# A change to a kernel

A Trainium2 kernel in Tile. Each change is traced through the code before it is run; then its result is given, and at the end why.

## The inputs

From the reference program:

~~~python
D_MODEL = 2048
BATCH = 1
SEQ = 256
DEPTH = 2
ATT_HEAD_DIM = 64
ATT_SLOTS = 8
DILATION_PAIRS = ((128, 1), (512, 4), (2048, 16))
N_DIL = len(DILATION_PAIRS)
ATT_HEADS = ATT_SLOTS * N_DIL
ATT_WIDTH = ATT_HEADS * ATT_HEAD_DIM
ATT_OUT = ATT_SLOTS * ATT_HEAD_DIM
SSD_HEAD_DIM = 64
SSD_INNER = D_MODEL // 2
SSD_HEADS = SSD_INNER // SSD_HEAD_DIM
SSD_GROUPS = 2
SSD_HPG = SSD_HEADS // SSD_GROUPS
SSD_STATE = 128
SSD_CONV = 5
SSD_CHUNK = 128
CONV_CH = SSD_INNER + 2 * SSD_GROUPS * SSD_STATE
POOL_WINDOWS = (2, 4, 8, 16)
POOL_GROUP = D_MODEL // 16
POOL_WIDTH = POOL_GROUP * len(POOL_WINDOWS)
MIX_WIDTH = ATT_OUT + SSD_INNER + POOL_WIDTH
IN_SIZES = (ATT_WIDTH, ATT_WIDTH, ATT_WIDTH, SSD_INNER, CONV_CH, 2 * SSD_HEADS, POOL_WIDTH)
IN_WIDTH = sum(IN_SIZES)
D_FF = -(-8 * D_MODEL // (3 * 256)) * 256
RMS_EPS = 1e-6
NEG_INF = -1e30
kernel_name = "hybrid_dilated_ssd_pool_encoder"
_drawn_inputs = setup_inputs
def setup_inputs(seed: int = 0) -> dict:
    key = jax.random.key(seed)
    ks = jax.random.split(key, 20)
    f32 = jnp.float32
    nrm = lambda k, shape, scale: jax.random.normal(k, shape, f32) * scale
    dt0 = jnp.exp(jax.random.uniform(ks[6], (DEPTH, 2, SSD_HEADS), f32) * (math.log(0.1) - math.log(0.001))
                  + math.log(0.001))
    return {
        "x": nrm(ks[0], (BATCH, SEQ, D_MODEL), 1.0),
        "norm1_w": 1.0 + nrm(ks[1], (DEPTH, D_MODEL), 0.02),
        "w_in": nrm(ks[2], (DEPTH, D_MODEL, IN_WIDTH), D_MODEL ** -0.5),
        "conv_w": nrm(ks[3], (DEPTH, SSD_CONV, CONV_CH), SSD_CONV ** -0.5),
        "conv_b": nrm(ks[4], (DEPTH, CONV_CH), 0.02),
        "dt_bias": dt0 + jnp.log(-jnp.expm1(-dt0)),
        "a_log": jnp.log(jax.random.uniform(ks[7], (DEPTH, 2, SSD_HEADS), f32, 1.0, 16.0)),
        "d_skip": 1.0 + nrm(ks[8], (DEPTH, SSD_HEADS), 0.02),
        "ssd_norm_w": 1.0 + nrm(ks[9], (DEPTH, SSD_INNER), 0.02),
        "pool_w": nrm(ks[10], (DEPTH, len(POOL_WINDOWS), POOL_GROUP, POOL_GROUP), POOL_GROUP ** -0.5),
        "pool_scale": 1.0 + nrm(ks[11], (DEPTH, POOL_WIDTH), 0.02),
        "w_out": nrm(ks[12], (DEPTH, MIX_WIDTH, D_MODEL), MIX_WIDTH ** -0.5),
        "norm2_w": 1.0 + nrm(ks[13], (DEPTH, D_MODEL), 0.02),
        "w_gate": nrm(ks[14], (DEPTH, D_MODEL, D_FF), D_MODEL ** -0.5),
        "w_up": nrm(ks[15], (DEPTH, D_MODEL, D_FF), D_MODEL ** -0.5),
        "w_down": nrm(ks[16], (DEPTH, D_FF, D_MODEL), D_FF ** -0.5),
        "final_norm_w": 1.0 + nrm(ks[17], (D_MODEL,), 0.02),
    }
def setup_inputs(seed=0):
    import zlib
    import numpy as np
    out = dict(_drawn_inputs(seed))
    spreads = {}
    factors = {'d_skip': 6.145,
     'ssd_norm_w': 3.456,
     'pool_scale': 5.417,
     'norm2_w': 3.356,
     'final_norm_w': 2.826}
    for name, (base, spread) in spreads.items():
        noise = np.random.default_rng([zlib.crc32(name.encode()), seed]).standard_normal(out[name].shape)
        drawn = base * np.exp(spread * noise) if base else spread * noise
        out[name] = __import__('jax').numpy.asarray(drawn.astype(out[name].dtype))
    for name, factor in factors.items():
        out[name] = (out[name] * factor).astype(out[name].dtype)
    return out
~~~

## The kernel

This version passes the check below.

~~~python
from contextlib import ExitStack
import numpy as np
import concourse.bass as bass
import concourse.tile as tile
from concourse import mybir
F32 = mybir.dt.float32
F32R = mybir.dt.float32r
AF = mybir.ActivationFunctionType
ALU = mybir.AluOpType
L = 2
T = 256
KT = 16
D = 2048
DFF = 5632
PARTS = (4, 4, 3)
ATT = 1536
INNER = 1024
EPS = 1e-6
SLOT_D = [2.0 ** (-(s + 1) / 3.0) for s in range(8)]
GROUP_C = [2.0 ** (-8.0 * g / 3.0) for g in range(3)]
P_N1, P_N2, P_CW, P_CB, P_SN, P_PS, P_DT, P_NUM = 0, 16, 32, 92, 104, 112, 116, 118
C_U, C_ONE, C_LW, C_ID, C_QS, C_NUM = 0, 128, 256, 384, 512, 516
LEAD = 3
RAW_AHEAD = 2
HELD = 2
HEADS_AT = 6
CONV_ORDER = (8, 9, 10, 11, 0, 1, 2, 3, 4, 5, 6, 7)
MIX_ATT = (8, 9, 10, 14)
MIX_POOL = (15, 13, 12, 11)
def trunk(ctx, tc, xT, xin, wall, par, fin, dsk, plw, cst, dtab, rcnt, out):
    nc = tc.nc
    PE, ACT, DVE, POOL = nc.tensor, nc.scalar, nc.vector, nc.gpsimd
    const = ctx.enter_context(tc.tile_pool(name="const", bufs=1))
    xres = ctx.enter_context(tc.tile_pool(name="xres", bufs=2))
    rawp = ctx.enter_context(tc.tile_pool(name="rawp", bufs=3))
    hlp = ctx.enter_context(tc.tile_pool(name="hlp", bufs=LEAD + 2))
    s2 = ctx.enter_context(tc.tile_pool(name="s2", bufs=38))
    s1 = ctx.enter_context(tc.tile_pool(name="s1", bufs=10))
    pp = ctx.enter_context(tc.tile_pool(name="pp", bufs=4))
    ep = ctx.enter_context(tc.tile_pool(name="ep", bufs=8))
    sm = ctx.enter_context(tc.tile_pool(name="sm", bufs=2))
    accp = ctx.enter_context(tc.tile_pool(name="accp", bufs=4, space=bass.MemoryType.PSUM))
    auxp = ctx.enter_context(tc.tile_pool(name="auxp", bufs=4, space=bass.MemoryType.PSUM))
    drp = ctx.enter_context(tc.tile_pool(name="drp", bufs=2, space=bass.MemoryType.DRAM))
    ctx.enter_context(tc.manual_schedule())
    def t2(name, dt=F32):
        return s2.tile([128, 512], dt, tag="t2", name=name)
    def t1(name, dt=F32):
        return s1.tile([128, 256], dt, tag="t1", name=name)
    def t3(name, dt=F32):
        return ep.tile([128, 3, T], dt, tag="e", name=name)
    def bank(name):
        return auxp.tile([128, 512], F32, tag="aux", name=name)
    units = []
    off = 0
    def add(kind, l, j, n=KT, **kw):
        nonlocal off
        w = n * 128
        units.append(dict(kind=kind, l=l, j=j, n=n, w=w, src=wall[off:off + 128 * w].rearrange("(p w) -> p w", p=128), **kw))
        off += 128 * w
    def build_units():
        for l in range(L):
            for j in range(8):
                add("z", l, j, q=j % 4, nq=4)
            add("dt", l, 0)
            for j in CONV_ORDER:
                add("xbc", l, j)
            for j in range(12):
                add("v", l, j, q=j % 4, nq=4)
            for j in range(24):
                add("qk", l, j)
            for j in (3, 2, 1, 0):
                add("u", l, j)
            for n in range(HELD):
                for q in range(3):
                    add("out", l, n, q=q, nq=4)
            for n in range(HELD):
                add("out", l, n, q=3, nq=4)
            for n in range(HELD, 4):
                for q in range(4):
                    add("out", l, n, q=q, nq=4)
            f0 = 0
            for p, nf in enumerate(PARTS):
                for f in range(f0, f0 + nf):
                    for kind in ("gate", "up"):
                        for q in range(4):
                            add(kind, l, f, q=q, nq=4)
                for n in range(4):
                    for q in range(nf):
                        add("down", l, n, q=q, nq=nf, part=p, f0=f0)
                f0 += nf
    build_units()
    NU = len(units)
    raw = {}
    halves = {}
    def load(i):
        if i < NU:
            u = units[i]
            raw[i] = rawp.tile([128, 2048], F32, tag="raw", name="raw")[:, :u["w"]]
            if i == 0:
                for c in range(0, 2048, 512):
                    nc.sync.dma_start(raw[i][:, c:c + 512], u["src"][:, c:c + 512])
            else:
                nc.sync.dma_start(raw[i], u["src"])
    def prep(hx):
        i, h = divmod(hx, 2)
        if i >= NU:
            return
        n = units[i]["n"]
        s = slice(0, (n + 1) // 2 * 128) if h == 0 else slice((n + 1) // 2 * 128, n * 128)
        w = s.stop - s.start
        hi = hlp.tile([128, 1024], F32R, tag="hi", name="whi")[:, :w]
        lo = hlp.tile([128, 1024], F32R, tag="lo", name="wlo")[:, :w]
        q = 512 if i == 0 else 1024
        for c in range(0, w, q):
            e = min(c + q, w)
            r = raw[i][:, s.start + c:s.start + e]
            ACT.copy(hi[:, c:e], r)
            DVE.tensor_tensor(lo[:, c:e], r, hi[:, c:e].bitcast(F32), op=ALU.subtract)
        halves[hx] = (hi, lo)
    xs = [xres.tile([128, D], F32, tag="xs", name="xs") for _ in range(2)]
    xt = {}
    def x_load(k):
        for kk in range(k, k + 4, 2):
            t = t2("xt")
            nc.sync.dma_start(t.rearrange("p (a b) -> p a b", a=2), xT[:, kk:kk + 2])
            xt[kk], xt[kk + 1] = t[:, :T], t[:, T:]
    epst = const.tile([128, 1], F32, name="epst")
    DVE.memset(epst, EPS)
    warm = const.tile([128, 1], F32, name="warm")
    ACT.activation(warm, epst, AF.Square)
    pr = const.tile([128, L, P_NUM], F32, name="pr")
    nc.sync.dma_start(pr, par)
    for i in range(RAW_AHEAD):
        x_load(4 * i)
        load(i)
    cs = const.tile([128, C_NUM], F32, name="cs")
    ds = const.tile([128, L, 16], F32, name="ds")
    dtb = const.tile([128, 2, 512], F32, name="dtb")
    def const_load(n):
        if n == 0:
            nc.sync.dma_start(cs, cst)
        elif n == 12:
            for c in range(2):
                nc.sync.dma_start(xs[c], xin[c])
        elif n == 4:
            nc.gpsimd.dma_start(ds, dsk.partition_broadcast(128))
            nc.sync.dma_start(dtb, dtab)
    triU = cs[:, C_U:C_U + 128]
    triL = cs[:, C_LW:C_LW + 128]
    ones = cs[:, C_ONE:C_ONE + 128]
    ident = cs[:, C_ID:C_ID + 128]
    st = {}
    def xpair(k, l, off, v=None):
        if k == 0:
            st["xp"] = [None] * KT
        t = t2("xp", F32R)
        v = xt[k] if v is None else v
        w = pr[:, l, off + k:off + k + 1]
        ACT.activation(t[:, :T], v, AF.Copy, scale=w)
        DVE.scalar_tensor_tensor(t[:, T:], v, w, t[:, :T].bitcast(F32), op0=ALU.mult, op1=ALU.subtract)
        st["xp"][k] = t
    def residual(n, accs):
        for c in range(2):
            x = xs[c][:, n * 512:n * 512 + 512]
            DVE.tensor_tensor(x, x, accs[c], op=ALU.add)
    def squares(n):
        if n == 0:
            st["ssq"] = sm.tile([128, 8], F32, name="ssq", bufs=1)
        for c in range(2):
            q = t2("sq")
            ACT.activation(q, xs[c][:, n * 512:n * 512 + 512], AF.Square, accum_out=st["ssq"][:, c * 4 + n:c * 4 + n + 1])
    def xtrans_feat(n, l, off, half):
        p = bank("xf")
        for b in range(2):
            f = (4 * n + 2 * half + b) * 128
            for c in range(2):
                PE.transpose(p[:, b * T + c * 128:b * T + c * 128 + 128], xs[c][:, f:f + 128], ident)
                yield
        for b in range(2):
            xpair(4 * n + 2 * half + b, l, off, p[:, b * T:b * T + T])
    def rstd_cols():
        r = sm.tile([128, T + 4], F32, name="rbc", bufs=1)
        q = r[:, T:T + 2]
        DVE.tensor_reduce(q, st["ssq"].rearrange("p (c n) -> p c n", c=2), axis=mybir.AxisListType.X, op=ALU.add)
        ACT.activation(q, q, AF.Sqrt, scale=1.0 / D, bias=epst)
        DVE.reciprocal(q, q)
        st["r"] = r
    def rstd_rows():
        r = st["r"]
        p = bank("rr")
        for c in range(2):
            PE.matmul(p[:, c * 128:c * 128 + 128], lhsT=r[:, T + c:T + c + 1].to_broadcast([128, 128]), rhs=ident,
                      start=True, stop=True)
            yield
        ACT.copy(r[:, :T], p[:, :T])
    def rstd_parity():
        r = st["r"]
        p = bank("rp")
        for c in range(2):
            PE.matmul(p[:, c:c + 1], lhsT=r[:, c:T:2], rhs=ident[:, :1], start=True, stop=True)
            yield
        DVE.tensor_copy(r[:, T + 2:T + 4], p[:, :2])
    def sqacc(k):
        if k == 0:
            st["sa"] = t1("sa")
            ACT.activation(st["sa"], xt[0], AF.Square)
        else:
            q = t1("sq")
            ACT.activation(q, xt[k], AF.Square)
            (DVE if k == KT - 1 else POOL).tensor_tensor(st["sa"], st["sa"], q, op=ALU.add)
    def stats_pe():
        p = bank("ss")
        sa = st["sa"]
        PE.matmul(p[:, :T], lhsT=ones, rhs=sa, start=True, stop=True)
        for c in range(2):
            PE.matmul(p[:, T + c:T + c + 1], lhsT=sa[:, c * 128:(c + 1) * 128], rhs=ones[:, :1],
                      start=True, stop=True)
            PE.matmul(p[:, T + 2 + c:T + 3 + c], lhsT=sa[:, c::2], rhs=ones[:, :1], start=True, stop=True)
        r = sm.tile([128, T + 4], F32, name="rbc", bufs=1)
        ACT.activation(r, p[:, :T + 4], AF.Sqrt, scale=1.0 / D, bias=epst)
        DVE.reciprocal(r, r)
        st["r"] = r
    def comb(acc, name="cd"):
        c = t1("cc")
        ACT.copy(c, acc[:, T:])
        d = t1(name)
        DVE.tensor_tensor(d, acc[:, :T], c, op=ALU.add)
        return d
    def weights(i, k):
        nh = (units[i]["n"] + 1) // 2
        hi, lo = halves[2 * i + k // nh]
        c = slice((k % nh) * 128, (k % nh) * 128 + 128)
        return hi[:, c], lo[:, c]
    def mm_tile(acc, w, rhs, first, last):
        hi, lo = w
        if not last:
            PE.matmul(acc, lhsT=hi, rhs=rhs, start=first, stop=False)
            side_slot()
        PE.matmul(acc[:, T:], lhsT=lo, rhs=rhs[:, :T], start=False, stop=False)
        side_slot()
        if last:
            PE.matmul(acc, lhsT=hi, rhs=rhs, start=False, stop=True)
    def mm_feature(i, operand, n, mid):
        acc = accp.tile([128, 512], F32, tag="acc", name="acc")
        for k in range(n):
            mid(k)
            mm_tile(acc, weights(i, k), operand(k), k == 0, k == n - 1)
        del halves[2 * i], halves[2 * i + 1]
        return acc
    def mm_token(i, operand, parity, mid):
        u = units[i]
        q, nq = u["q"], u["nq"]
        key = u["kind"], u["j"] if u["kind"] not in ("z", "v") else u["j"] // 4
        if q == 0:
            st["tacc", key] = [accp.tile([128, 512], F32, tag="acc", name="acc") for _ in range(2)]
        accs = st["tacc", key]
        for kk in range(4):
            for k in range(4 * kk, 4 * kk + 4):
                mid(k)
            hi, lo = halves[2 * i + kk // 2]
            s = slice((kk % 2) * 512, (kk % 2) * 512 + 512)
            xk = operand(4 * q + kk)
            for c in range(2):
                if parity:
                    xh, xl = xk[:, c:T:2], xk[:, T + c:2 * T:2]
                else:
                    xh, xl = xk[:, c * 128:c * 128 + 128], xk[:, T + c * 128:T + c * 128 + 128]
                a = accs[c]
                first, last = (q == 0 and kk == 0), (q == nq - 1 and kk == 3)
                PE.matmul(a, lhsT=xh, rhs=hi[:, s], start=first, stop=False)
                PE.matmul(a, lhsT=xh, rhs=lo[:, s], start=False, stop=False)
                side_slot()
                PE.matmul(a, lhsT=xl, rhs=hi[:, s], start=False, stop=last)
                side_slot()
        del halves[2 * i], halves[2 * i + 1]
        return st.pop(("tacc", key)) if q == nq - 1 else None
    sched = {}
    def at(step, fn, *a, pos=6):
        sched.setdefault(step, []).append((pos, fn, a))
    active = []
    def run_side(step, k):
        todo = [t for t in sched.get(step, []) if t[0] == k]
        if todo:
            sched[step] = [t for t in sched[step] if t[0] != k]
            if not sched[step]:
                del sched[step]
        for _, fn, a in todo:
            g = fn(*a)
            if g is not None:
                active.append(g)
    def side_slot():
        if active:
            try:
                next(active[0])
            except StopIteration:
                active.pop(0)
                side_slot()
    def side_flush():
        while active:
            side_slot()
    def dt_evac(l, acc):
        S = st["ssd"]
        r = st["r"]
        c = t1("dc")
        ACT.copy(c[:32], acc[:32, T:])
        ta, tb = t3("dta"), t3("dtb")
        x, w, u = (ta[:, n] for n in range(3))
        ln, e, da = (tb[:, n] for n in range(3))
        DVE.tensor_tensor(x[:32], acc[:32, :T], c[:32], op=ALU.add)
        DVE.tensor_tensor(x[:32], x[:32], r[:32, :T], op=ALU.mult)
        DVE.tensor_scalar(x[:32], x[:32], pr[:32, l, P_DT:P_DT + 1], None, op0=ALU.add)
        DVE.scalar_tensor_tensor(w[:32], x[:32], -1.0, x[:32], op0=ALU.mult, op1=ALU.min)
        S.update(xv=x, w=w, u=u, ln=ln, ev=e, da=da)
    def dt_exp(l):
        S = st["ssd"]
        w = S["w"]
        ACT.activation(w[:32], w[:32], AF.Exp)
        ea = sm.tile([128, 1], F32, name="ea")
        ACT.activation(ea[:32], pr[:32, l, P_DT + 1:P_DT + 2], AF.Exp)
        S["ea"] = ea
    def dt_ln():
        S = st["ssd"]
        u, ln = S["u"], S["ln"]
        DVE.tensor_scalar(u[:32], S["w"][:32], 1.0, None, op0=ALU.add)
        ACT.activation(ln[:32], u[:32], AF.Ln)
    def dt_fin():
        S = st["ssd"]
        x, w, u, ea, ln, e, da = (S.pop(n) for n in ("xv", "w", "u", "ea", "ln", "ev", "da"))
        DVE.tensor_scalar(e[:32], u[:32], -1.0, None, op0=ALU.add)
        DVE.tensor_tensor(e[:32], w[:32], e[:32], op=ALU.subtract)
        DVE.reciprocal(u[:32], u[:32])
        DVE.tensor_tensor(e[:32], e[:32], u[:32], op=ALU.mult)
        DVE.tensor_tensor(e[:32], e[:32], ln[:32], op=ALU.add)
        dt = w
        DVE.scalar_tensor_tensor(dt[:32], x[:32], 0.0, e[:32], op0=ALU.max, op1=ALU.add)
        DVE.tensor_scalar(da[:32], dt[:32], ea[:32], -1.0, op0=ALU.mult, op1=ALU.mult)
        S["dt"], S["da"] = dt, da
    def dt_cols():
        S = st["ssd"]
        p = bank("dtp")
        for n, src in enumerate((S["dt"], S["da"])):
            for c in range(2):
                o = (2 * n + c) * 32
                PE.transpose(p[:, o:o + 32], src[:32, c * 128:(c + 1) * 128], ident[:32, :32])
                yield
        dc = sm.tile([128, 4, 32], F32, name="dcol")
        DVE.tensor_copy(dc, p[:, :128].rearrange("p (a b) -> p a b", a=4))
        S["dcol"] = dc
        del S["dt"], S["da"]
    def cumsums():
        S = st["ssd"]
        dc = S["dcol"]
        p = bank("cum")
        for c in range(2):
            a = dc[:, 2 + c]
            PE.matmul(p[:, c * 32:c * 32 + 16], lhsT=triU, rhs=a[:, :16], start=True, stop=True)
            yield
            PE.matmul(p[:, c * 32 + 16:c * 32 + 32], lhsT=triL, rhs=a[:, 16:], start=True, stop=True)
            yield
        PE.matmul(p[:, 64:80], lhsT=ones, rhs=dc[:, 2, :16], start=True, stop=True)
        yield
        PE.matmul(p[:, 80:96], lhsT=ones, rhs=dc[:, 3, 16:], start=True, stop=True)
        yield
        q = bank("cumr")
        for c in range(2):
            a = dc[:, 2 + c]
            PE.matmul(q[:16, c * 128:c * 128 + 128], lhsT=a[:, :16], rhs=triU, start=True, stop=True)
            yield
            PE.matmul(q[:16, T + c * 128:T + c * 128 + 128], lhsT=a[:, 16:], rhs=triL, start=True, stop=True)
            yield
        ac = sm.tile([128, 2, 32], F32, name="acol")
        DVE.tensor_copy(ac, p[:, :64].rearrange("p (a b) -> p a b", a=2))
        nb = sm.tile([128, 32], F32, name="nbias")
        DVE.tensor_tensor(nb[:, :16], p[:, 64:80], ac[:, 0, :16], op=ALU.subtract)
        DVE.tensor_tensor(nb[:, 16:], p[:, 80:96], ac[:, 1, 16:], op=ALU.subtract)
        rows = t2("rows")
        ACT.copy(rows[:16], q[:16])
        dr = drp.tile([16, 512], F32, name="rowd")
        nc.gpsimd.dma_start(dr, rows[:16])
        S.update(ac=ac, nb=nb, dr=dr)
    def conv(l, j, acc):
        S = st["ssd"]
        d = comb(acc)
        pad = pp.tile([128, 272], F32, tag="pad", name="pad")
        POOL.memset(pad[:, 0:2], 0.0)
        POOL.memset(pad[:, T + 2:T + 4], 0.0)
        POOL.tensor_tensor(pad[:, 2:T + 2], d, st["r"][:, :T], op=ALU.mult)
        S["pad", j] = pad
    def conv_tap0(l, j):
        S = st["ssd"]
        a = t1("cv")
        w = P_CW + 5 * j
        ACT.activation(a, S["pad", j][:, 0:T], AF.Copy, scale=pr[:, l, w:w + 1])
        S["cv", j] = a
    def conv_taps(l, j):
        S = st["ssd"]
        pad, a = S.pop(("pad", j)), S["cv", j]
        w = P_CW + 5 * j
        for m in range(1, 5):
            DVE.scalar_tensor_tensor(a, pad[:, m:m + T], pr[:, l, w + m:w + m + 1], a, op0=ALU.mult, op1=ALU.add)
    def conv_silu(l, j):
        S = st["ssd"]
        if j < 8:
            o = t1("xf")
            S["xf", j] = o
        else:
            g = (j - 8) % 2
            if j < 10:
                S["bc", g] = t2("bc")
            o = S["bc", g][:, (j - 8) // 2 * T:(j - 8) // 2 * T + T]
        ACT.activation(o, S.pop(("cv", j)), AF.Silu, bias=pr[:, l, P_CB + j:P_CB + j + 1])
    def cb(g):
        S = st["ssd"]
        bc = S.pop(("bc", g))
        p = bank("cb")
        for c in range(2):
            PE.matmul(p[:, c * T:(c + 1) * T], lhsT=bc[:, c * 128:(c + 1) * 128], rhs=bc[:, T:], start=True, stop=True)
            yield
        m = t2("cbm")
        m2 = t1("cbm2")
        DVE.tensor_tensor(m[:, :T], p[:, :T], cs[:, C_U:C_U + T], op=ALU.mult)
        DVE.tensor_tensor(m[:, T:T + 128], p[:, T + 128:], triU, op=ALU.mult)
        DVE.tensor_tensor(m[:, T + 128:], p[:, :128], triL, op=ALU.mult)
        DVE.tensor_tensor(m2, p[:, T:], cs[:, C_ONE:C_ONE + T], op=ALU.mult)
        S["cb", g] = (m, m2)
    def xtrans(j):
        S = st["ssd"]
        xf = S.pop(("xf", j))
        g = j // 4
        if j % 4 == 0:
            for c in range(2):
                S["x", c, g] = t2("xs")
        p = bank("xt")
        for c in range(2):
            PE.transpose(p[:, c * 128:(c + 1) * 128], xf[:, c * 128:(c + 1) * 128], ident)
            yield
        o = (j % 4) * 128
        ACT.copy(S["x", 0, g][:, o:o + 128], p[:, :128])
        DVE.tensor_copy(S["x", 1, g][:, o:o + 128], p[:, 128:256])
    def row_load(h):
        S = st["ssd"]
        t = t2("rowb")
        nc.gpsimd.dma_start(t, S["dr"][h].partition_broadcast(128))
        S["row", h] = t
    def decay(h):
        S = st["ssd"]
        row = S.pop(("row", h))
        e = t3("e").rearrange("p a (c b) -> p (a c) b", c=2)
        ac = S["ac"]
        f, b = h, 16 + h
        POOL.tensor_scalar(e[:, 0], row[:, 0:128], ac[:, 0, f:f + 1], 0.0, op0=ALU.subtract, op1=ALU.min)
        POOL.tensor_scalar(e[:, 2], row[:, 128:256], ac[:, 1, f:f + 1], 0.0, op0=ALU.subtract, op1=ALU.min)
        POOL.tensor_scalar(e[:, 3], row[:, 256:384], ac[:, 0, b:b + 1], 0.0, op0=ALU.subtract, op1=ALU.min)
        POOL.tensor_scalar(e[:, 5], row[:, 384:512], ac[:, 1, b:b + 1], 0.0, op0=ALU.subtract, op1=ALU.min)
        S["e", h] = (e, row)
    def decay_exp(h):
        S = st["ssd"]
        e, row = S["e", h]
        nb = S["nb"]
        f, b = h, 16 + h
        ACT.activation(e[:, 1], row[:, 128:256], AF.Exp, bias=nb[:, f:f + 1])
        ACT.activation(e[:, 4], row[:, 256:384], AF.Exp, bias=nb[:, b:b + 1])
        for o in (0, 3):
            v = e[:, o:o + 3:2]
            ACT.activation(v, v, AF.Exp)
        S["e", h] = e
    def gmat(h):
        S = st["ssd"]
        e = S["e", h]
        m, m2 = S["cb", h // 8]
        dc = S["dcol"]
        f, b = h, 16 + h
        def stt(o, s, msk):
            DVE.scalar_tensor_tensor(o, o, s, msk, op0=ALU.mult, op1=ALU.mult)
        ef = e.rearrange("p a b -> p (a b)")
        stt(ef[:, 0:256], dc[:, 0, f:f + 1], m[:, 0:256])
        stt(ef[:, 256:384], dc[:, 1, f:f + 1], m[:, 256:384])
        stt(ef[:, 384:512], dc[:, 0, b:b + 1], m[:, 384:512])
        stt(ef[:, 512:768], dc[:, 1, b:b + 1], m2)
        DVE.tensor_tensor(e[:, 0:3:2], e[:, 0:3:2], e[:, 3:6:2], op=ALU.add)
    def ymm(h):
        S = st["ssd"]
        e = S.pop(("e", h))
        g, hh = divmod(h, 8)
        if hh == 0:
            S["y", g] = [bank("y") for _ in range(2)]
        s = slice(hh * 64, hh * 64 + 64)
        x0, x1 = S["x", 0, g][:, s], S["x", 1, g][:, s]
        for c, (b0, b1) in enumerate(((0, 4), (1, 2))):
            y = S["y", g][c]
            PE.matmul(y[:, s], lhsT=e[:, b0], rhs=x0, start=True, stop=False)
            yield
            PE.matmul(y[:, s], lhsT=e[:, b1], rhs=x1, start=False, stop=True)
            yield
    def z_evac(g, accs):
        S = st["ssd"]
        for c in range(2):
            z = t2("zs")
            ACT.activation(z, accs[c], AF.Silu, scale=st["r"][:, T + c:T + c + 1])
            S["z", c, g] = z
    def gate_skip(l, g):
        S = st["ssd"]
        for c in range(2):
            x = S["x", c, g].rearrange("p (h e) -> p h e", h=8)
            POOL.tensor_tensor(x, x, ds[:, l, g * 8:g * 8 + 8].to_broadcast([128, 8, 64]), op=ALU.mult)
    def gate_mul(g):
        S = st["ssd"]
        ss = S["ss", g] = sm.tile([128, 2], F32, name="yss")
        for c in range(2):
            x, z = S.pop(("x", c, g)), S["z", c, g]
            DVE.tensor_tensor(x, S["y", g][c], x, op=ALU.add)
            DVE.tensor_tensor(z, z, x, op=ALU.mult)
            ACT.activation(x, z, AF.Square, accum_out=ss[:, c:c + 1])
        S.pop(("y", g))
    def gate_norm(g):
        S = st["ssd"]
        q = sm.tile([128, 2], F32, name="ysq")
        ACT.activation(q, S.pop(("ss", g)), AF.Sqrt, scale=1.0 / 512, bias=epst)
        rr = sm.tile([128, 2], F32, name="yr")
        DVE.reciprocal(rr, q)
        for c in range(2):
            z = S["z", c, g]
            DVE.tensor_scalar(z, z, rr[:, c:c + 1], None, op0=ALU.mult)
    def gate2(l, g, half):
        S = st["ssd"]
        p = bank("yt")
        for b in range(2):
            o = (2 * half + b) * 128
            for c in range(2):
                PE.transpose(p[:, b * T + c * 128:b * T + c * 128 + 128], S["z", c, g][:, o:o + 128], ident)
                yield
        for b in range(2):
            kt = g * 4 + 2 * half + b
            t = t2("mix", F32R)
            w = pr[:, l, P_SN + kt:P_SN + kt + 1]
            v = p[:, b * T:(b + 1) * T]
            ACT.activation(t[:, :T], v, AF.Copy, scale=w)
            DVE.scalar_tensor_tensor(t[:, T:], v, w, t[:, :T].bitcast(F32), op0=ALU.mult, op1=ALU.subtract)
            st["mix"][kt] = t
        if half == 1:
            for c in range(2):
                del S["z", c, g]
    def v_evac(g, accs):
        for c in range(2):
            t = t2("v")
            col = T + c if g == 0 else T + 2 + c
            ACT.activation(t, accs[c], AF.Copy, scale=st["r"][:, col:col + 1])
            st["v", g, c] = t
    def qk_evac(pair, m, acc):
        if m % 3 == 0:
            st["qk", pair, m // 3] = t3("qk")
        d = comb(acc)
        o = st["qk", pair, m // 3][:, m % 3]
        if m < 3:
            DVE.scalar_tensor_tensor(o, d, cs[:, C_QS + pair:C_QS + pair + 1], st["r"][:, :T],
                                     op0=ALU.mult, op1=ALU.mult)
        else:
            DVE.tensor_tensor(o, d, st["r"][:, :T], op=ALU.mult)
    def qk_split(pair, sl):
        q, k = st["qk", pair, 0], st["qk", pair, 1]
        a, b = (slice(64 * n, 64 * n + 64) for n in (sl, 1 - sl))
        qs, kh, kl = t3("qs", F32R), t3("kh", F32R), t3("kl", F32R)
        POOL.memset(kl[b].bitcast(F32), 0.0)
        ACT.copy(qs[a], q[a])
        ACT.copy(kh[a], k[a])
        ACT.copy(kh[b], k[a])
        DVE.tensor_tensor(qs[b], q[a], qs[a].bitcast(F32), op=ALU.subtract)
        DVE.tensor_tensor(kl[a], k[a], kh[a].bitcast(F32), op=ALU.subtract)
        st["qks", pair, sl] = (qs, kh, kl)
        if sl == 1:
            del st["qk", pair, 0], st["qk", pair, 1]
    def att_a(pair, c):
        p = [bank("sc") for _ in range(2)]
        for sl in range(2):
            qs, kh, kl = st["qks", pair, sl]
            for o, n, m in ((0, T, 0), (T, 128, 1), (T + 128, 128, 2)):
                for kx in (kh, kl):
                    PE.matmul(p[sl][:, o:o + n], lhsT=qs[:, m, c::2], rhs=kx[:, m] if m == 0 else kx[:, m, c::2],
                              start=(kx is kh), stop=(kx is kl))
                    yield
        if c == 1:
            for sl in range(2):
                del st["qks", pair, sl]
        for sl in range(2):
            s = t2("s")
            mx = sm.tile([128, 4], F32, tag="mx", name="mx", bufs=6)
            DVE.tensor_tensor_reduce(s, p[sl], dtb[:, c], scale=SLOT_D[2 * pair + sl], scalar=-3e38, op0=ALU.add,
                                     op1=ALU.max, accum_out=mx[:, 0:1])
            DVE.tensor_scalar(mx[:, 1:2], mx[:, 0:1], -1.0, None, op0=ALU.mult)
            ACT.activation(s, s, AF.Exp, bias=mx[:, 1:2], accum_out=mx[:, 2:3])
            st["p", pair, sl, c] = (s, mx)
    def att_b(pair, sl, c):
        s, mx = st["p", pair, sl, c]
        p = bank("pt")
        for b in range(4):
            PE.transpose(p[:, b * 128:b * 128 + 128], s[:, b * 128:b * 128 + 128], ident)
            yield
        t = t2("pts")
        ACT.copy(t, p)
        st["p", pair, sl, c] = (t, mx)
    def att_c(pair, sl, c):
        t, mx = st.pop(("p", pair, sl, c))
        if sl == 0 and c == 0:
            st["o", pair] = t1("o")
        p = bank("op")
        s = slice((2 * pair + sl) * 64, (2 * pair + sl) * 64 + 64)
        vs = (st["v", 0, 0], st["v", 0, 1], st["v", 1, c], st["v", 2, c])
        for b in range(4):
            PE.matmul(p[:, :64], lhsT=t[:, b * 128:b * 128 + 128], rhs=vs[b][:, s], start=(b == 0), stop=(b == 3))
            yield
        o = c * 128 + sl * 64
        DVE.reciprocal(mx[:, 3:4], mx[:, 2:3])
        DVE.tensor_scalar(st["o", pair][:, o:o + 64], p[:, :64], mx[:, 3:4], None, op0=ALU.mult)
    def att_d(pair):
        o = st.pop(("o", pair))
        p = bank("ot")
        for c in range(2):
            PE.transpose(p[:, c * 128:c * 128 + 128], o[:, c * 128:c * 128 + 128], ident)
            yield
        t = t2("mix", F32R)
        pv = p[:, :T].rearrange("p (c j) -> p j c", c=2)
        hv = t[:, :T].rearrange("p (j c) -> p j c", c=2)
        lv = t[:, T:].rearrange("p (j c) -> p j c", c=2)
        ACT.copy(hv, pv)
        DVE.tensor_tensor(lv, pv, hv.bitcast(F32), op=ALU.subtract)
        st["mix"][MIX_ATT[pair]] = t
        if pair == 3:
            for g in range(3):
                for c in range(2):
                    del st["v", g, c]
    def pool_load(l):
        t = t2("plw")
        nc.gpsimd.dma_start(t, plw[l])
        st["plw"] = t
        st["rc"] = [t2("rc") for _ in range(2)]
        for n in range(2):
            nc.gpsimd.dma_start(st["rc"][n], rcnt[n].partition_broadcast(128))
    def pool_evac(g, acc):
        d = comb(acc)
        up = pp.tile([128, 272], F32, tag="pad", name="pad")
        POOL.memset(up[:, 0:8], 0.0)
        POOL.memset(up[:, T + 8:T + 16], 0.0)
        DVE.tensor_tensor(up[:, 8:T + 8], d, st["r"][:, :T], op=ALU.mult)
        a = up
        lo, hi = 0, 272
        for m in range(g + 1):
            b = pp.tile([128, 272], F32, tag="pad2", name="pad2", bufs=2)
            sh = (1, 0) if m == 0 else (1 << (m - 1), 1 << (m - 1))
            lo, hi = lo + sh[0], hi - sh[1]
            POOL.tensor_tensor(b[:, lo:hi], a[:, lo - sh[0]:hi - sh[0]], a[:, lo + sh[1]:hi + sh[1]], op=ALU.add)
            a = b
        m = t1("pm")
        POOL.tensor_tensor(m, a[:, 8:T + 8], st["rc"][g // 2][:, (g % 2) * T:(g % 2) * T + T], op=ALU.mult)
        POOL.tensor_tensor(m, m, up[:, 8:T + 8], op=ALU.subtract)
        st["pm", g] = m
    def pool_mm(l, g):
        m = st.pop(("pm", g))
        p = bank("pl")
        PE.matmul(p[:, :T], lhsT=st["plw"][:, g * 128:g * 128 + 128], rhs=m, start=True, stop=True)
        yield
        t = t2("mix", F32R)
        w = pr[:, l, P_PS + g:P_PS + g + 1]
        ACT.activation(t[:, :T], p[:, :T], AF.Copy, scale=w)
        DVE.scalar_tensor_tensor(t[:, T:], p[:, :T], w, t[:, :T].bitcast(F32), op0=ALU.mult, op1=ALU.subtract)
        st["mix"][MIX_POOL[g]] = t
        if g == 0:
            del st["plw"], st["rc"]
    def ff_up(f, accs):
        st["fv"] = []
        for c in range(2):
            v = t2("fv")
            DVE.scalar_tensor_tensor(v, accs[c], st["r"][:, T + c:T + c + 1], st["sg"][c], op0=ALU.mult, op1=ALU.mult)
            st["fv"].append(v)
        del st["sg"]
    def ff_trans(f, half, fv):
        p = bank("ft")
        for b in range(2):
            o = (2 * half + b) * 128
            for c in range(2):
                PE.transpose(p[:, b * T + c * 128:b * T + c * 128 + 128], fv[c][:, o:o + 128], ident)
                yield
        for b in range(2):
            t = t2("ffp", F32R)
            v = p[:, b * T:b * T + T]
            ACT.copy(t[:, :T], v)
            DVE.tensor_tensor(t[:, T:], v, t[:, :T].bitcast(F32), op=ALU.subtract)
            st["ff", 4 * f + 2 * half + b] = t
    def fin_load():
        st["fw"] = [t2("fw") for _ in range(4)]
        for n in range(4):
            nc.gpsimd.dma_start(st["fw"][n], fin[n * 512:n * 512 + 512].partition_broadcast(128))
    def fin_weight(n):
        for c in range(2):
            x = xs[c][:, n * 512:n * 512 + 512]
            POOL.tensor_tensor(x, x, st["fw"][n], op=ALU.mult)
    def final():
        q = sm.tile([128, 2], F32, name="fsq")
        DVE.tensor_reduce(q, st["ssq"].rearrange("p (c n) -> p c n", c=2), axis=mybir.AxisListType.X, op=ALU.add)
        ACT.activation(q, q, AF.Sqrt, scale=1.0 / D, bias=epst)
        r = sm.tile([128, 2], F32, name="fr")
        DVE.reciprocal(r, q)
        for c in range(2):
            x = xs[c][:, 1536:]
            DVE.scalar_tensor_tensor(x, x, r[:, c:c + 1], st["fw"][3], op0=ALU.mult, op1=ALU.mult)
            (nc.sync if c == 0 else nc.scalar).dma_start(out[c][:, 1536:], x)
        for c, a, b, on_act in ((0, 0, 512, True), (1, 0, 512, False), (0, 512, 1024, True), (1, 512, 1536, False),
                                (0, 1024, 1536, True)):
            x = xs[c][:, a:b]
            if on_act:
                ACT.activation(x, x, AF.Copy, scale=r[:, c:c + 1])
            else:
                DVE.tensor_scalar(x, x, r[:, c:c + 1], None, op0=ALU.mult)
            nc.sync.dma_start(out[c][:, a:b], x)
    def evac(i, acc):
        u = units[i]
        kind, l, j = u["kind"], u["l"], u["j"]
        if kind == "dt":
            dt_evac(l, acc)
            at(i + 2, dt_exp, l, pos="b")
            at(i + 3, dt_ln, pos="b")
            at(i + 4, dt_fin, pos="a")
            at(i + 5, dt_cols)
            at(i + 7, cumsums)
            st["mix"] = [None] * 16
        elif kind == "xbc":
            conv(l, j, acc)
            at(i + 2, conv_tap0, l, j, pos="c")
            at(i + 3, conv_taps, l, j, pos="a")
            at(i + 4, conv_silu, l, j, pos="b")
            if j < 8:
                at(i + 5, xtrans, j)
            elif j == 11:
                at(i + 5, cb, 0)
                at(i + 6, cb, 1)
            if j == HEADS_AT:
                b = i + 2
                for h in range(16):
                    at(b + h - (0 if h == 0 else 1), row_load, h, pos="a")
                    at(b + h + 1, decay, h, pos="a")
                    at(b + h + 1, decay_exp, h, pos="b")
                    at(b + h + 2, gmat, h, pos="b")
                    at(b + h + 3, ymm, h)
                b += 1
                for g in range(2):
                    at(b + 8 * g + 10, gate_skip, l, g, pos="a")
                    at(b + 8 * g + 11, gate_mul, g, pos="c")
                    at(b + 8 * g + 12, gate_norm, g, pos="b")
                    at(b + 8 * g + 13, gate2, l, g, 0)
                    at(b + 8 * g + 14, gate2, l, g, 1)
        elif kind == "z":
            if j == 3:
                st["ssd"] = {}
            if j % 4 == 3:
                if i == 3:
                    at(i + 2, z_evac, 0, acc, pos="c")
                else:
                    z_evac(j // 4, acc)
        elif kind == "v":
            if j % 4 == 3:
                v_evac(j // 4, acc)
        elif kind == "qk":
            pair, m = divmod(j, 6)
            qk_evac(pair, m, acc)
            if m == 5:
                b = i + 3 if pair == 0 else i + 2
                at(i + 1, qk_split, pair, 0, pos="d")
                at(i + 2, qk_split, pair, 1, pos="a")
                for c in range(2):
                    at(b + c, att_a, pair, c, pos=9)
                    for sl in range(2):
                        at(b + c + 1, att_b, pair, sl, c, pos=5)
                        at(b + c + 2, att_c, pair, sl, c, pos=2)
                at(b + 4, att_d, pair, pos=1)
        elif kind == "u":
            if j == 3:
                pass
            pool_evac(j, acc)
            at(i + 2, pool_mm, l, j, pos=11)
        elif kind == "out":
            residual(j, acc)
            squares(j)
            at(i + 2, xtrans_feat, j, l, P_N2, 0, pos=2)
            at(i + 2, xtrans_feat, j, l, P_N2, 1, pos=10)
            if j == 3:
                at(i + 3, rstd_cols, pos="b")
        elif kind == "gate":
            st["sg"] = []
            for c in range(2):
                s = t2("sg")
                ACT.activation(s, acc[c], AF.Silu, scale=st["r"][:, T + c:T + c + 1])
                st["sg"].append(s)
        elif kind == "up":
            ff_up(j, acc)
            fv = st.pop("fv")
            at(i + 2, ff_trans, j, 0, fv, pos=2)
            at(i + 2, ff_trans, j, 1, fv, pos=10)
        elif kind == "down":
            residual(j, acc)
            if u["part"] == len(PARTS) - 1:
                squares(j)
                if l + 1 < L:
                    at(i + 2, xtrans_feat, j, l + 1, P_N1, 0, pos=2)
                    at(i + 2, xtrans_feat, j, l + 1, P_N1, 1, pos=10)
                    if j == 3:
                        at(i + 3, rstd_cols, pos="b")
                        at(i + 4, rstd_rows, pos=2)
                        at(i + 5, rstd_parity, pos=2)
                else:
                    if j == 0:
                        ACT.activation(warm, epst, AF.Sqrt)
                        fin_load()
                    if j < 3:
                        fin_weight(j)
            if j == 3:
                for f in range(4 * u["f0"], 4 * (u["f0"] + u["nq"])):
                    del st["ff", f]
    for k in range(4):
        xpair(k, 0, P_N1)
    prep(0)
    prep(1)
    prev = None
    for i, u in enumerate(units):
        kind, l, j = u["kind"], u["l"], u["j"]
        if i + RAW_AHEAD < 4:
            x_load(4 * (i + RAW_AHEAD))
        load(i + RAW_AHEAD)
        const_load(i)
        run_side(i, "a")
        if i < 3:
            for k in range(4 * i + 4, 4 * i + 8):
                xpair(k, 0, P_N1)
        for h in (2 * i + 2, 2 * i + 3, 2 * i + 4):
            if 2 <= h < 8 and h == 2 * i + 4 or h > 8 and h == 2 * i + 2:
                continue
            prep(h)
        run_side(i, "b")
        if i < 4:
            for k in range(4 * i, 4 * i + 4):
                sqacc(k)
        if prev is not None:
            evac(i - 1, prev)
        run_side(i, "c")
        run_side(i, "d")
        if kind == "qk" and j == 12:
            pool_load(l)
        mid = lambda k, step=i: run_side(step, k)
        if kind in ("z", "v", "out", "gate", "up", "down"):
            if kind == "out":
                operand = lambda k: st["mix"][k]
            elif kind == "down":
                operand = lambda k, f0=u["f0"]: st["ff", 4 * f0 + k]
            else:
                operand = lambda k: st["xp"][k]
            prev = mm_token(i, operand, kind == "v" and j >= 4, mid)
        else:
            prev = mm_feature(i, lambda k: st["xp"][k], u["n"], mid)
        side_flush()
        assert i not in sched, (i, sched[i])
        if l == 0 and kind == "z" and j == 4:
            stats_pe()
            xt.clear()
    evac(NU - 1, prev)
    final()
def _constants():
    p = np.arange(128)
    c = np.zeros((128, C_NUM), np.float32)
    c[:, C_U:C_U + 128] = p[:, None] <= p[None, :]
    c[:, C_ONE:C_ONE + 128] = 1.0
    c[:, C_LW:C_LW + 128] = p[:, None] >= p[None, :]
    c[:, C_ID:C_ID + 128] = np.eye(128)
    for j in range(4):
        c[:64, C_QS + j] = 0.125 / SLOT_D[2 * j]
        c[64:, C_QS + j] = 0.125 / SLOT_D[2 * j + 1]
    d = np.full((128, 2, 512), -1e30, np.float64)
    for k in range(2):
        t = 2 * p + k
        s = np.arange(T)
        r = np.abs(t[:, None] - s[None, :])
        d[:, k, :T] = np.where(r <= 64, -r * GROUP_C[0], -1e30)
        r = np.abs(t[:, None] - t[None, :])
        d[:, k, T:T + 128] = np.where(r % 4 == 0, -r * GROUP_C[1], -1e30)
        d[:, k, T + 128:] = np.where(r % 16 == 0, -r * GROUP_C[2], -1e30)
    s = np.arange(T)
    n = [np.minimum(s + w // 2, T) - np.maximum(s - w // 2, 0) for w in (2, 4, 8, 16)]
    rc = (1.0 / np.stack(n)).astype(np.float32).reshape(2, 512)
    return c, d.astype(np.float32), rc
def _feature(w):
    k, n = w.shape[0] // 128, w.shape[1] // 128
    return w.reshape(k, 128, n, 128).transpose(2, 1, 0, 3).reshape(n, 128, k * 128)
def _token(w):
    q, n = w.shape[0] // 512, w.shape[1] // 512
    return w.reshape(q, 4, 128, n, 512).transpose(3, 0, 2, 1, 4).reshape(n, q, 128, 2048)
def _pack(inp):
    out = []
    put = lambda a: out.append(np.ascontiguousarray(a).reshape(-1))
    for l in range(L):
        w = inp["w_in"][l]
        q, k, v, z, xbc, dt, u = np.split(w, np.cumsum([ATT, ATT, ATT, INNER, 1536, 32])[:6], axis=1)
        put(_token(z))
        dtp = np.zeros((D, 128), np.float32)
        dtp[:, :32] = dt
        put(_feature(dtp))
        put(_feature(xbc)[list(CONV_ORDER)])
        put(_token(v))
        qf, kf = _feature(q), _feature(k)
        for p in range(4):
            put(qf[[p, 4 + p, 8 + p]])
            put(kf[[p, 4 + p, 8 + p]])
        put(_feature(u)[::-1])
        rows = [None] * KT
        for n in range(8):
            rows[n] = 4 + n
        for n in range(4):
            rows[MIX_ATT[n]] = n
            rows[MIX_POOL[n]] = 12 + n
        o = _token(inp["w_out"][l].reshape(KT, 128, D)[rows].reshape(D, D))
        for n in range(HELD):
            put(o[n][:3])
        for n in range(HELD):
            put(o[n][3])
        put(o[HELD:])
        g, up = _token(inp["w_gate"][l]), _token(inp["w_up"][l])
        gu = np.stack([g, up], axis=1)
        f0 = 0
        for n in PARTS:
            put(gu[f0:f0 + n])
            put(_token(inp["w_down"][l][f0 * 512:(f0 + n) * 512]))
            f0 += n
    return np.concatenate(out)
def kernel(**inputs):
    import concourse.bacc as bacc
    from concourse.bass_utils import run_bass_kernel_spmd
    inp = {k: np.ascontiguousarray(v) for k, v in inputs.items()}
    wall = _pack(inp)
    par = np.zeros((128, L, P_NUM), np.float32)
    for l in range(L):
        def cols(a):
            return a.reshape(-1, 128).T
        par[:, l, P_N1:P_N1 + 16] = cols(inp["norm1_w"][l])
        par[:, l, P_N2:P_N2 + 16] = cols(inp["norm2_w"][l])
        par[:, l, P_CW:P_CW + 60] = inp["conv_w"][l].reshape(5, 12, 128).transpose(2, 1, 0).reshape(128, 60)
        par[:, l, P_CB:P_CB + 12] = cols(inp["conv_b"][l])
        par[:, l, P_SN:P_SN + 8] = cols(inp["ssd_norm_w"][l])
        par[:, l, P_PS:P_PS + 4] = cols(inp["pool_scale"][l])
        par[:32, l, P_DT] = inp["dt_bias"][l].reshape(32)
        par[:32, l, P_DT + 1] = inp["a_log"][l].reshape(32)
    cst, dtab, rcnt = _constants()
    arrays = dict(
        xT=np.ascontiguousarray(inp["x"][0].reshape(T, KT, 128).transpose(2, 1, 0)),
        xin=inp["x"][0].reshape(2, 128, D), wall=wall, par=par,
        fin=inp["final_norm_w"],
        dsk=inp["d_skip"],
        plw=np.ascontiguousarray(inp["pool_w"].transpose(0, 2, 1, 3).reshape(L, 128, 512)),
        cst=cst, dtab=dtab, rcnt=rcnt,
    )
    nc = bacc.Bacc("TRN2", target_bir_lowering=False, num_devices=1)
    aps = [nc.dram_tensor(n, a.shape, mybir.dt.from_np(a.dtype), kind="ExternalInput").ap() for n, a in arrays.items()]
    aps.append(nc.dram_tensor("out", (2, 128, D), F32, kind="ExternalOutput").ap())
    with tile.TileContext(nc) as tc, ExitStack() as ctx:
        trunk(ctx, tc, *aps)
    r = run_bass_kernel_spmd(nc, [arrays], core_ids=[0])
    return np.ascontiguousarray(r.results[0]["out"].reshape(1, T, D))
~~~

## The check

Each version is built for the chip and then run in the instruction-level simulator with its race detector on. The run must end, and the outputs must be finite and agree with the reference within bounds. A version can fail by a data race, a semaphore race, a deadlock, NaN or inf, wrong values, a read of memory that it has not written, or a refusal by the build. The simulator fills memory that was never written with NaN and refuses most reads of bytes that still belong to an earlier tile. Tile gives a tile its slot at its first write; tiles of one tag take their slots in the order in which the code first writes them, while other ready work may be reordered; a deadlock over slots is found when the kernel is built.

## Change 1, to the kernel above

~~~diff
--- before.py
+++ after.py
@@ -557,31 +557,16 @@
                                      op0=ALU.mult, op1=ALU.mult)
         else:
             DVE.tensor_tensor(o, d, st["r"][:, :T], op=ALU.mult)
-    def qk_split(pair, sl):
+    def att_a(pair, c):
         q, k = st["qk", pair, 0], st["qk", pair, 1]
-        a, b = (slice(64 * n, 64 * n + 64) for n in (sl, 1 - sl))
-        qs, kh, kl = t3("qs", F32R), t3("kh", F32R), t3("kl", F32R)
-        POOL.memset(kl[b].bitcast(F32), 0.0)
-        ACT.copy(qs[a], q[a])
-        ACT.copy(kh[a], k[a])
-        ACT.copy(kh[b], k[a])
-        DVE.tensor_tensor(qs[b], q[a], qs[a].bitcast(F32), op=ALU.subtract)
-        DVE.tensor_tensor(kl[a], k[a], kh[a].bitcast(F32), op=ALU.subtract)
-        st["qks", pair, sl] = (qs, kh, kl)
-        if sl == 1:
+        p = [bank("sc") for _ in range(2)]
+        for o, n, m in ((0, T, 0), (T, 128, 1), (T + 128, 128, 2)):
+            for sl in range(2):
+                a = slice(64 * sl, 64 * sl + 64)
+                PE.matmul(p[sl][:, o:o + n], lhsT=q[a, m, c::2], rhs=k[a, m] if m == 0 else k[a, m, c::2],
+                          start=True, stop=True)
+        if c == 1:
             del st["qk", pair, 0], st["qk", pair, 1]
-    def att_a(pair, c):
-        p = [bank("sc") for _ in range(2)]
-        for sl in range(2):
-            qs, kh, kl = st["qks", pair, sl]
-            for o, n, m in ((0, T, 0), (T, 128, 1), (T + 128, 128, 2)):
-                for kx in (kh, kl):
-                    PE.matmul(p[sl][:, o:o + n], lhsT=qs[:, m, c::2], rhs=kx[:, m] if m == 0 else kx[:, m, c::2],
-                              start=(kx is kh), stop=(kx is kl))
-                    yield
-        if c == 1:
-            for sl in range(2):
-                del st["qks", pair, sl]
         for sl in range(2):
             s = t2("s")
             mx = sm.tile([128, 4], F32, tag="mx", name="mx", bufs=6)
@@ -589,35 +574,33 @@
                                      op1=ALU.max, accum_out=mx[:, 0:1])
             DVE.tensor_scalar(mx[:, 1:2], mx[:, 0:1], -1.0, None, op0=ALU.mult)
             ACT.activation(s, s, AF.Exp, bias=mx[:, 1:2], accum_out=mx[:, 2:3])
-            st["p", pair, sl, c] = (s, mx)
+            DVE.reciprocal(mx[:, 3:4], mx[:, 2:3])
+            DVE.tensor_scalar(s, s, mx[:, 3:4], None, op0=ALU.mult)
+            st["p", pair, sl, c] = s
     def att_b(pair, sl, c):
-        s, mx = st["p", pair, sl, c]
+        s = st["p", pair, sl, c]
         p = bank("pt")
         for b in range(4):
             PE.transpose(p[:, b * 128:b * 128 + 128], s[:, b * 128:b * 128 + 128], ident)
             yield
         t = t2("pts")
         ACT.copy(t, p)
-        st["p", pair, sl, c] = (t, mx)
-    def att_c(pair, sl, c):
-        t, mx = st.pop(("p", pair, sl, c))
-        if sl == 0 and c == 0:
-            st["o", pair] = t1("o")
-        p = bank("op")
-        s = slice((2 * pair + sl) * 64, (2 * pair + sl) * 64 + 64)
+        st["p", pair, sl, c] = t
+    def att_c(pair, c):
+        if c == 0:
+            st["op", pair] = bank("op")
+        p = st["op", pair]
+        pt = [st.pop(("p", pair, sl, c)) for sl in range(2)]
         vs = (st["v", 0, 0], st["v", 0, 1], st["v", 1, c], st["v", 2, c])
         for b in range(4):
-            PE.matmul(p[:, :64], lhsT=t[:, b * 128:b * 128 + 128], rhs=vs[b][:, s], start=(b == 0), stop=(b == 3))
-            yield
-        o = c * 128 + sl * 64
-        DVE.reciprocal(mx[:, 3:4], mx[:, 2:3])
-        DVE.tensor_scalar(st["o", pair][:, o:o + 64], p[:, :64], mx[:, 3:4], None, op0=ALU.mult)
-    def att_d(pair):
-        o = st.pop(("o", pair))
-        p = bank("ot")
-        for c in range(2):
-            PE.transpose(p[:, c * 128:c * 128 + 128], o[:, c * 128:c * 128 + 128], ident)
-            yield
+            for sl in range(2):
+                h = (2 * pair + sl) * 64
+                PE.matmul(p[64 * sl:64 * sl + 64, c * 128:c * 128 + 128], lhsT=vs[b][:, h:h + 64],
+                          rhs=pt[sl][:, b * 128:b * 128 + 128], start=(b == 0), stop=(b == 3))
+        del pt
+        if c == 0:
+            return
+        del st["op", pair]
         t = t2("mix", F32R)
         pv = p[:, :T].rearrange("p (c j) -> p j c", c=2)
         hv = t[:, :T].rearrange("p (j c) -> p j c", c=2)
@@ -764,14 +747,11 @@
             qk_evac(pair, m, acc)
             if m == 5:
                 b = i + 3 if pair == 0 else i + 2
-                at(i + 1, qk_split, pair, 0, pos="d")
-                at(i + 2, qk_split, pair, 1, pos="a")
                 for c in range(2):
                     at(b + c, att_a, pair, c, pos=9)
                     for sl in range(2):
                         at(b + c + 1, att_b, pair, sl, c, pos=5)
-                        at(b + c + 2, att_c, pair, sl, c, pos=2)
-                at(b + 4, att_d, pair, pos=1)
+                    at(b + c + 2, att_c, pair, c, pos=2)
         elif kind == "u":
             if j == 3:
                 pass
~~~

### Trace

1. The diff in order.
   - `qk_split` goes, with its `qs`, `kh`, `kl` tiles (tag "e") and the Pool memset.
   - `att_a` becomes a plain function. It multiplies F32 slices of the `qk` tiles, 64 partitions per slot, into two "aux" banks, and deletes `st["qk", ...]` at c == 1.
   - The softmax reciprocal and scaling move into `att_a`; `st["p", ...]` holds one tile.
   - `att_b` follows that form.
   - `att_c(pair, c)` writes feature-major output into one "op" bank kept across c = 0 and 1. The body of `att_d` joins it, and tile `o` (tag "t1") goes.
   - The schedule drops `qk_split` and `att_d`, with one `att_c` per c.

2. Are the new score operands legal? `lhsT=q[a, m, c::2]` is 64 partitions by 128 columns, and `rhs=k[a, m]` is 64 by 256, or 64 by 128 for m = 1, 2. With sl = 1 both start at partition 64, a legal row position. Both come from `t3("qk")`, F32. Outputs are at columns 0:256, 256:384, 384:512 of `p[sl]`: 512 fp32, one bank. `sa[:, c::2]` in `stats_pe` has the same stepped F32 stationary form. All 128 partitions and 512 columns are written before `tensor_tensor_reduce` reads them. Legal.

3. Do the two row tiles meet in a bank? sl = 0 uses rows 0-63 and writes only `p[0]`; sl = 1 uses rows 64-127 and writes only `p[1]`. The Trainium skill's page on PSUM forbids different row tiles in one bank at once, and two live "aux" tiles are two banks. A former holder of either bank was read by ACT or DVE before its release, so its matmul is over before the new write. No collision follows.

4. Is the score the same number? The removed code put hi(q) in one half and lo(q) in the other against hi(k) in both, plus hi(q) against lo(k). That sum approximates q·k over 64 features. The new product is q·k directly in F32. `C_QS` still scales q and `scale=SLOT_D[...]` still follows. Query order in the output partitions is t = 2p + c, which agrees with `dtb[:, c]`. Key columns are 0:256 natural, then parity c twice, as before. Values agree.

5. Are q and k written before `att_a`, and alive? For l = 0: z is units 0-7, dt 8, xbc 9-20, v 21-32, qk 33-56, u 57-60. Pair 0 has j = 5 at unit 38, evacuated in step 39; b = 41, so `att_a` runs in steps 41 and 42 at k = 9. All six slices were written by `qk_evac` by then. Pair 1 evacuates unit 44 in step 45, with b = 46. Pair 3 has unit 56, evacuated in 57, b = 58 and 59, where u units have n = 16, so k = 9 occurs. Deletion waits for c = 1.

6. Can tag "e" (8 slots) jam now that `qk` lives longer? Pair 0's two tiles last until step 42. Pair 1's first appears in step 40 and its second in step 43. Heads run `decay(h)` in 22 + h and `ymm(h)` in 24 + h, ending at 39, about three tiles at once. The peak is about 2 + 1 + 3, and six split tiles per pair vanished. Slots suffice.

7. Non-generator functions: `run_side` appends only if `g is not None`. `att_a` has no `yield` left, and neither does `att_c`, so both run on call. `att_b` still yields; `side_flush()` completes it in step b + c + 1, before `att_c` in b + c + 2 pops its tile. For pair 0, `att_b` c = 0 is in 42 and `att_c` c = 0 in 43; c = 1 is in 43 and 44. The names meet.

8. Softmax: Exp gives `mx[:, 2:3]`, DVE inverts it to `mx[:, 3:4]` and multiplies `s` in place. The ACT-to-DVE and DVE-to-DVE dependencies run through Tile tiles, so waits are generated. Each row has its own key unmasked (distance 0), and Exp subtracts the row's maximum, so the sum is at least 1. `att_c` no longer divides, so normalisation happens once.

9. The new output product: `lhsT=vs[b][:, h:h + 64]` is 128 by 64, `rhs=pt[sl][:, b*128...]` is 128 keys by 128 queries, and the output is partitions 64·sl..64·sl+63, columns c·128..c·128+127. That is feature by query, exactly what `att_d` made by transposing `o`. For pair 3, h is 384 and 448, inside 512. `vs` blocks match the key blocks, including parity c.

10. Do the interleaved groups spoil each other? Order is sl 0 start, sl 1 start, then sl 0 accumulating. The Trainium skill's PSUM page says a first matmul clears written-bits over the bank only in the 32-partition quadrants it writes. sl 0 touches quadrants 0-1 and sl 1 touches 2-3, so the second start leaves the first group's bits. At c = 1 the start clears the bits of c = 0's columns, but that group has ended and data stays. The same page permits different column tiles in one bank on disjoint partitions. Both sums hold.

11. Can the kept "op" bank starve "aux" (4 slots)? Pair 0 holds it from step 43 to 44. `y` of g = 1 was freed by `gate_mul` in 41, and this pair's `sc` banks were read in 42. In 43 come two `pt` and one `yt`, each evacuated with no dependence on "op". Pair 1's `sc` begin in 46. For pair 3 the hold is 60 to 61, beside `pl`. Three slots circulate, so no cycle forms.

12. Lifetimes and consumers: the pair 3 `del st["v", ...]` comes after the last matmul, with local `vs` dropping at return. `pv` reads all four written quarters of the bank. Mix 14 is ready in step 61 and first used by out q = 3 at unit 67; pairs 0 to 2 are earlier. For `att_c`, c = 0 returns before the mix write. Nothing is read unwritten.

13. The riskiest access is the interleaved accumulation in the shared "op" bank; `p[64 * sl:64 * sl + 64, ...]` closes it by keeping the slots in separate quadrants. No fault was found, so the expected result is a pass.

Verdict before the run: it passes the check (chance of passing: 88 in 100).

### Result

The version deadlocked.

~~~text
DeadlockException: Deadlock detected!
Tile raw_3611 (needed by I-3612, InstDMACopy from kernel.py::104) is waiting for a slot of tag 'raw' (without tag= or offset=, a tile's tag is its name) of pool 'rawp' (bufs=3); all of that tag's slots are held by raw_3396, raw_3480, raw_3551.
Tile pts_3465 (needed by I-3466, InstTensorCopy from kernel.py::587) is waiting for a slot of tag 't2' of pool 's2' (bufs=38); all of that tag's slots are held by mix_2248, mix_2251, mix_2325, mix_2328, mix_2804, mix_2807, mix_2847, mix_2868, mix_2871, mix_3198, plw_2904, pts_3432, rc_2906, rc_2907, s_3450, s_3457, v_1610, v_1612, v_1837, v_1839, v_2063, v_2065, xp_118, xp_121, xp_124, xp_127, xp_149, xp_152, xp_155, xp_158, xp_212, xp_215, xp_218, xp_221, xp_270, xp_273, xp_276, xp_279.
If the tiles on a line above must be live at the same time, raise bufs= for their tag or give some of them another tag.
  line 940, in kernel: with tile.TileContext(nc) as tc, ExitStack() as ctx:
~~~

## Trying a fix

The `t2` line lists 38 holders: 16 `xp`, 10 `mix`, 6 `v`, 2 `rc`, `plw`, hence 35, plus `pts_3432`, `s_3450`, `s_3457`. This is pair 2, step 53. Two `att_b` generators start at k = 5; eight side slots reach the second one's fourth transpose, not its `ACT.copy(t, p)`. At k = 9 `att_a` for c = 1, no longer a generator because the change removed its `yield`, runs at once and takes both `s` slots. `pts_3465` then waits, while `pts_3432` ends only in `att_c` after `pts_3465`, and both `s` tiles end in a later `att_b`. `raw_3611` on its own line likely queues behind. A repair can put both `pts` writes first. A `yield` in `att_a` restores that queue; `att_c` follows a flushed step and needs none.

~~~diff
--- before.py
+++ after.py
@@ -566,4 +566,5 @@
                 PE.matmul(p[sl][:, o:o + n], lhsT=q[a, m, c::2], rhs=k[a, m] if m == 0 else k[a, m, c::2],
                           start=True, stop=True)
+            yield
         if c == 1:
             del st["qk", pair, 0], st["qk", pair, 1]
~~~

Both `pts` tiles now precede the new `s` tiles. With 35 held, the second `s` waits, but `att_c` at k = 2 of the next step frees both `pts` without it. Pair 3 has 35 held too once `pool_evac` for j = 2 has read `rc[1]` for the last time in step 59, so the second `s` tile waits likewise, and `pool_mm` behind it; `sc`, `pl`, `op` fit the four banks, and `xp` slots free during unit 60. That tight count and the untested shared `op` bank are the remaining risks; a pass is likely. Chance of passing: 82 in 100.

The patched version passed the check.

The run confirms that with `yield` back the build gets past the slots and that the shared "op" bank gives right values in the simulator; the patched version was not run on a chip. It does not show how many slots stay free, nor test the bank counts in the forecast. The patch cures the fault. It gives up only `att_a` running on call. `att_c` shows no place that needs the same line.

## Why change 1 failed

The rule is that tiles of one tag get their slots in the order of their first writes, and a slot given to a later-needed tile must not be one that an earlier link of the same chain still needs. Here the chain is `att_b` for c = 0, then `att_c` for c = 0, then `att_b` for c = 1.

The two score tiles and the two transposed tiles together ask for one slot more than is left for pair 2. That excess remains in the patched version and is harmless there, because the tile left waiting is a score tile, and `att_c` frees its slot without reading it.

The originally passing kernel was protected by the `yield` in `att_a`, which queued it behind both `att_b` generators.

On a chip. The build stops while the instructions are being ordered, so no program exists and nothing reaches a chip.

The trace in hindsight. Step 13's expected pass was false, and the gap is in step 7, whose statements are true but stop short. It says "both run on call" and closes with "The names meet". It checked that `att_b` ends before `att_c` pops its tile, and never asked what moves when `att_a` at `pos=9` no longer queues behind the `att_b` generators begun at `pos=5`.

No step counted tag `t2`. Steps 6 and 11 counted "e" and "aux" only, and step 11's "no cycle forms" covers "aux" alone.

The printed code showed it. `active` is served from `active[0]`, `mm_tile` gives two slots per non-last tile, and each `att_b` needs five resumptions, the fifth of the first also starting the second. Adding up the live tiles of `t2` for pair 2 gives 39 against `bufs=38`, so the order of first writes had to be checked.

To carry over. When a generator that queued side work becomes a function run at once, recount the first-write order of each shared tag against the generators still active at that `pos`. With the tag near full, check that what frees a slot does not stand on its queue behind a reader of the tile still waiting.
